# A change to a kernel

A Trainium2 kernel in raw Bass. Each change is traced through the code before it is run; then its result is given, and at the end why.

## The inputs

From the reference program:

~~~python
D_MODEL = 2048
BATCH = 1
SEQ = 256
DEPTH = 1
GRID_W = 64
D_ATTN = D_MODEL // 2
HEAD_DIM = 128
N_ATTN_HEADS = D_ATTN // HEAD_DIM
WIN_R = 8
WIN_C = 16
D_REC = D_MODEL - D_ATTN
REC_BLOCKS = 8
REC_BLOCK_W = D_REC // REC_BLOCKS
CONV_W = 4
C_RG = 8.0
D_IN_PROJ = 3 * D_ATTN + 2 * D_REC
D_FF = -(-8 * D_MODEL // (3 * 256)) * 256
D_PLE = 256
EPS = 1e-6
NEG_INF = -1e9
GLA_HEADS = 4
GLA_DK = 64
GLA_DV = 128
GLA_GATE_RANK = 16
GLA_TAU = 16.0
GLA_CHUNK = 64
DIL_HEADS = 12
DIL_PATTERNS = ((128, 1), (512, 4), (2048, 16))
ROPE_THETA = 500000.0
ROPE_DIM = HEAD_DIM // 4
MASK_VALUE = -1e30
PEER_HEADS = 8
PEER_NKEYS = 128
PEER_NEXPERTS = PEER_NKEYS * PEER_NKEYS
PEER_QDIM = 256
PEER_TOPK = 16
PEER_TOKEN_BLOCK = 128
GLA_QK_W = GLA_HEADS * GLA_DK
GLA_V_W = GLA_HEADS * GLA_DV
DIL_W = DIL_HEADS * HEAD_DIM
MIX_W = GLA_V_W + DIL_W
IN_SPLITS = (GLA_QK_W, GLA_QK_W, GLA_V_W, GLA_GATE_RANK, GLA_GATE_RANK, GLA_V_W, DIL_W, DIL_W, DIL_W)
IN_W = sum(IN_SPLITS)
def setup_inputs(seed=0):
    out = dict(first_inputs(seed))
    for name, value in second_inputs(seed + 1).items():
        if name != "x":
            out[name + "_2"] = value
    return out
def setup_inputs(seed=0):
    import zlib
    import numpy as np
    out = dict(_drawn_inputs(seed))
    spreads = {}
    factors = {'rpb': 4.123,
     'b_rg_a': 8.0,
     'b_rg_i': 8.0,
     'g_attn_out': 3.862,
     'g_rec_out': 3.746,
     'g_mix_post': 2.938,
     'g_ffn_pre': 3.043,
     'g_ffn_post': 3.99,
     'g_ple_pre': 7.586,
     'g_ple_post': 4.067,
     'norm1_g_2': 5.567,
     'gla_up_f_2': 3.262,
     'gla_bias_f_2': 6.991,
     'gla_up_b_2': 3.577,
     'gla_bias_b_2': 7.076,
     'gla_out_g_2': 25.692,
     'q_norm_g_2': 8.0,
     'k_norm_g_2': 8.0,
     'norm2_g_2': 33.68}
    for name, (base, spread) in spreads.items():
        noise = np.random.default_rng([zlib.crc32(name.encode()), seed]).standard_normal(out[name].shape)
        drawn = base * np.exp(spread * noise) if base else spread * noise
        out[name] = jnp.asarray(drawn.astype(out[name].dtype))
    for name, factor in factors.items():
        out[name] = (out[name] * factor).astype(out[name].dtype)
    return out
~~~

## The kernel

This version passes the check below. Parts that the changes do not touch are left out, as marked.

~~~python
import numpy as np
import concourse.bass as bass
from concourse import mybir
from contextlib import ExitStack
F32 = mybir.dt.float32
F32R = mybir.dt.float32r
U32 = mybir.dt.uint32
BF16 = mybir.dt.bfloat16
ALU = mybir.AluOpType
ACT = mybir.ActivationFunctionType
AX = mybir.AxisListType
P = 128
T = 256
TT = T // P
D = 2048
# ... lines 16 to 26 left out
NKEY = 128
PIECE = 1024
STAGES = [("in1", 80), ("out1", 32), ("ffn", 176), ("down", 88), ("gate", 36), ("in2", 96),
          ("out2", 32), ("query", 32), ("peer_down", 256), ("peer_up", 256)]
ROUND0, _n = {}, 0
for _name, _pieces in STAGES:
    ROUND0[_name] = _n // 4
# ... lines 34 to 36 left out
def after(name, pieces):
    return 4 * ROUND0[name] + pieces
# ... lines 39 to 46 left out
for _name, _w in [("ident", 128), ("iota", 128), ("ones", 128), ("cos", 32), ("sin", 32),
# ... lines 48 to 51 left out
def shape_constants():
# ... lines 53 to 59 left out
    put("iota", np.broadcast_to(lane, (P, P)))
    half = 16
    inv = np.float32(500000.0) ** (-np.arange(half, dtype=np.float32) / np.float32(half))
    ang = (np.arange(T, dtype=np.float32)[:, None] * inv[None, :]).astype(np.float32)
    put("cos", np.cos(ang).reshape(TT, P, half).transpose(1, 0, 2))
    put("sin", np.sin(ang).reshape(TT, P, half).transpose(1, 0, 2))
# ... lines 66 to 79 left out
def build(nc, stream, cols, cons, band, dil, x, rpb, w_gates, gains, p_t, w_gd, up_fb,
          qk_gain, qk_cols, sub_keys, spill, out):
    ctx = ExitStack()
    with ctx:
        def sem(name):
            return ctx.enter_context(nc.semaphore(name))
        base = -(-nc.sbuf_base // 32) * 32
        ctx.enter_context(nc.sbuf_tensor("whole", [P, (nc.sbuf_top - nc.sbuf_base - 32) // 4], F32))
        def place(name, shape, at, dt=F32):
            return nc.alloc_sbuf_tensor_at(name, shape, dt, offset=base + at)
        cons_sb = place("cons_sb", [P, NCONS], 0)
        cols_sb = place("cols_sb", [P, NCOLS], NCONS * 4)
        X_AT = 8032
        STATS = 320
        small = place("small", [P, STATS], X_AT - 4 * STATS)
        rbc = place("rbc", [P, T], 4608)
# ... lines 96 to 106 stand in the diff
        xx = place("xx", [P, KB, 2, T], X_AT, F32R)
        xh, xl = xx[:, :, 0, :], xx[:, :, 1, :]
        raw = place("raw", [P, 4, PIECE], RING_AT)
        hi = place("hi", [P, 4, PIECE], RING_AT + 16384, F32R)
        lo = place("lo", [P, 2, PIECE], RING_AT + 32768, F32R)
# ... lines 112 to 120 left out
        ident, ones, iota = con("ident"), con("ones"), con("iota")
        def st(i, n=1):
            return small[:, i:i + n]
        ps = ctx.enter_context(nc.psum_tensor("ps", [P, 8, 512], F32))
        loaded = [sem(f"loaded{k}") for k in range(4)]
        hi_done, unit_used, half_used = sem("hi_done"), sem("unit_used"), sem("half_used")
        lo_done = [sem(f"lo_done{k}") for k in range(4)]
        free_d, free_a = sem("free_d"), sem("free_a")
        x_hi, x_lo = sem("x_hi"), sem("x_lo")
        dch, ach = sem("dve_chain"), sem("act_chain")
        got_ident, got_cols, got_const, got_wg, got_bias, got_gain = (sem(n) for n in (
            "got_ident", "got_cols", "got_const", "got_gate_weights", "got_bias", "got_gain"))
        idle_set = sem("idle_set")
        got_ple, got_in2 = sem("got_ple"), sem("got_in2")
        yg_summed, yg_ready = sem("yg_summed"), sem("yg_ready")
        got_x = [sem(f"got_x{c}") for c in range(4)]
        rx_done, dg_done, rr_done, rbc_done = (sem(n) for n in (
            "rx_done", "diagonal_done", "rows_done", "rbc_done"))
        gate_raw = sem("gate_raw")
        spilled, got_h = sem("spilled"), sem("got_h")
        h_new, ss_done, ms_done, rms_done, xn_done, tr_done = (sem(n) for n in (
            "h_new", "ss_done", "ms_done", "rms_done", "xn_done", "tr_done"))
        conv_done, gates_done, tanh_done, decay_done, z_done, sqrt_done = (
            sem(n) for n in ("conv_done", "gates_done", "tanh_done", "decay_done", "z_done",
                             "sqrt_done"))
        soft_e, soft_c = sem("soft_e"), sem("soft_c")
        at_s, at_b, at_m, at_e, at_p, at_t, at_c, at_o, at_f = (sem(n) for n in (
            "scores_done", "bias_added", "max_done", "exp_done", "probs_ready", "probs_turned",
            "probs_copied", "heads_done", "heads_copied"))
        mo_sq, mo_sum, mo_ms, mo_rt, mo_ready = (sem(n) for n in (
            "mo_sq", "mo_sum", "mo_ms", "mo_rt", "mo_ready"))
        scan_done, mo_made = sem("scan_done"), sem("mo_made")
        act_post, prod_done = sem("act_post"), sem("prod_done")
        p_hi, p_lo = sem("p_hi"), sem("p_lo")
        sig_done, ple_free, pz_squared = sem("sig_done"), sem("ple_free"), sem("pz_squared")
        hid_hi = sem("hid_hi")
        first_done, h_half = sem("first_done"), sem("h_half")
        gate_summed, up_summed, down_summed = (sem(n) for n in (
            "gate_summed", "up_summed", "down_summed"))
        out_stored = sem("out_stored")
        g_pe, g_dve, g_act = sem("gla_pe"), sem("gla_dve"), sem("gla_act")
        qk_reduced, qk_ms, qk_rt, qk_ready, q_turned, k_turned, q_copied, k_copied = (
            sem(n) for n in ("qk_reduced", "qk_ms", "qk_rt", "qk_ready",
                             "q_turned", "k_turned", "q_copied", "k_copied"))
        got_dil, got_keys = sem("got_dil"), sem("got_keys")
        lists_read = sem("lists_read")
        key_scores, route_m, route_e, route_ready, route_turned, routed = (
# ... lines 168 to 173 stand in the diff
        fin_done = sem("fin_done")
        block = ctx.enter_context(nc.Block())
        XRW = 260
        def xr(n):
            return ps[:, 4 + n % 4, 0:XRW]
# ... lines 179 to 194 left out
        bias = place("bias", [P, HEADS1, TT, T], W_AT + 16384)
# ... lines 196 to 214 left out
        SS, MS, RT, RI = 0, 2, 4, 6
        SSP = 8
        NM, SM, SI = 16, 24, 32
        LAMW = 40
        CSP = 104
# ... lines 220 to 226 left out
        RX, EPSX, RXS = 314, 316, 318
        BUILD = [0, 2, 3, 4, 6]
        assert RXS + 2 <= STATS
# ... lines 230 to 263 left out
        keys_t = place("keys_t", [P, KB, NKEY], W2_AT + 16384)
        sc_rest = place("sc_rest", [P, 32, NKEY], W2_AT + 24576)
# ... lines 266 to 268 left out
        R_AT = W2_AT + 40960
        top = place("top", [P, 32, 16], R_AT)
        top_u = place("top_u", [P, 32, 16], R_AT + 2048, U32)
        best = place("best", [P, 16, 16], R_AT + 6144)
        pos = place("pos", [P, 16, 16], R_AT + 7168, U32)
# ... lines 274 to 280 stand in the diff
        RSUM = 296
        gm = place("gm", [P, NKEY, T], W_AT)
        GATE0 = 48
        GROUPS = T // HOTS
        iota_ps = ps[:, 7, 0:P]
# ... lines 286 to 292 stand in the diff
        class Chain:
            def __init__(self, eng, s):
                self.eng, self.s, self.n, self.reg, self.per, self.k = eng, s, 0, None, 0, 0
            def value(self):
                return self.n if self.reg is None else self.reg * self.per + (self.n + self.k)
            def inc(self, ins):
                if self.reg is None:
                    self.n += 1
                else:
                    self.k += 1
                ins.then_inc(self.s, 1)
            def wait(self):
                self.eng.wait_ge(self.s, self.value())
            def link(self, ins):
                self.inc(ins)
                self.wait()
            def enter(self, reg, per):
                self.reg, self.per, self.k = reg, per, 0
            def leave(self, times):
                assert self.k == self.per, (self.k, self.per)
# ... lines 313 to 321 left out
        def inc_at(d, c, half):
            nth = 1 if (d, c) in ((0, 2), (1, 1)) else 0
            return ps[:, 4 + c % 2 + 2 * nth, half * T:(half + 1) * T]
# ... lines 325 to 332 left out
        def _(sp):
# ... lines 334 to 338 left out
            with sp.Fori(1, ROUNDS) as i:
# ... lines 340 to 350 left out
        def _(pool):
            def take_lo(i, k, first):
                pool.wait_ge(hi_done, i * 4 + (k + 1))
                for half, used in enumerate((half_used, unit_used)):
                    if not (first and k < 2):
                        pool.wait_ge(used, i * 4 + (k - 1))
                    n = slice(half * NCH, (half + 1) * NCH)
                    nc.gpsimd.tensor_tensor(lo[:, k % 2, n], raw[:, k, n],
                                            hi[:, k, n].bitcast(F32), ALU.subtract)\
# ... lines 360 to 362 left out
            with pool.Fori(1, ROUNDS) as i:
# ... lines 364 to 366 left out
        def _(act):
# ... lines 368 to 373 left out
            def take_hi(i, k, first=False):
                if isinstance(i, int) and (i, k) in ahead:
                    return
                act.wait_ge(loaded[k], i * 16 + 16)
                if not first:
                    act.wait_ge(unit_used, i * 4 + (k - 3))
                nc.scalar.activation(hi[:, k, :], raw[:, k, :], ACT.Copy).then_inc(hi_done, 1)
# ... lines 381 to 384 left out
            def x_split(n, gain, *kbs):
                for kb in kbs:
                    act.wait_ge(tr_done, 16 * n + kb + 1)
                    nc.scalar.activation(xh[:, kb, :], tr_slot(kb % 8), ACT.Copy,
                                         scale=col(gain, kb)).then_inc(x_hi, 1)
# ... lines 390 to 400 left out
            def x_root(n):
# ... lines 402 to 406 left out
                for tt in range(TT):
                    ins = nc.scalar.activation(st(RT + tt), st(SSP + 4 * tt + 3), ACT.Sqrt,
                                               scale=1.0 / D, bias=st(MS + tt))
# ... lines 410 to 437 left out
            nc.scalar.activation(st(LAMW, 16), st(LAMW, 16), ACT.Exp, scale=-1.0).then_inc(soft_e, 1)
            act.dma_start(wg[:], w_gates).then_inc(got_wg, 16)
            act.dma_start(band_sb[:], band).then_inc(got_wg, 16)
            def tanh_group(g, n):
# ... lines 442 to 447 left out
                nc.scalar.activation(to, ps[:, 4 + n // 2, (n % 2) * T:(n % 2) * T + T], ACT.Tanh,
                                     scale=0.5, bias=st(BA2 + 16 * which + 8 * z + n))\
                    .then_inc(tanh_done, 1)
            def decay(z, n):
# ... lines 452 to 455 left out
                nc.scalar.activation(t[:, n, :], th_a[:, z, n, :], ACT.Tanh, scale=st(CSP + c),
                                     bias=st(CSP + c)).then_inc(ach, 1)
                chain.n += 1
                chain.wait()
                nc.scalar.activation(th_a[:, z, n, :], th_a[:, z, n, :], ACT.Exp,
                                     scale=st(CSP + 16 + c), bias=st(CSP + 16 + c))\
# ... lines 462 to 473 left out
            def bias_load():
                act.wait_ge(gates_done, 4)
                act.dma_start(bias[:], rpb).then_inc(got_bias, 16)
            def attend(n0, heads, slots, times):
                s_sb, p_sb_, pt = slots
                def exps(h):
                    n = n0 + h
                    act.wait_ge(at_m, n + 1)
                    for qt in range(TT):
                        if times is None:
                            ins = nc.scalar.activation(
                                p_sb_[:, h % 2, qt, :], s_sb[:, h % 2, qt, :], ACT.Exp,
                                bias=st(NM + 2 * (h % 4) + qt),
                                accum_out=st(SM + 2 * (h % 4) + qt))
                        else:
                            ins = nc.scalar.activation(
                                p_sb_[:, h % 2, qt, :], s_sb[:, h % 2, qt, :], ACT.Exp,
                                bias=st(NM + 2 * (h % 4) + qt))
# ... lines 492 to 505 left out
            def mo_split(branch):
                src, to, kb0 = ((xc, xrec[:, :, 0, :], 8), (attn_t, xh, 0))[branch]
                for n in range(8):
                    act.wait_ge(mo_ready, 2 + n // 2 if branch else 1)
                    nc.scalar.activation(to[:, n, :], src[:, n, :], ACT.Copy,
                                         scale=col("g_mo", kb0 + n)).then_inc(x_hi, 1)
# ... lines 512 to 576 left out
            def post_root(n, squared, value):
                act.wait_ge(act_post, 2 * n + 1)
                act.wait_ge(squared, value)
                for tt in range(TT):
                    ins = nc.scalar.activation(st(RT + tt), st(SSP + 4 * tt + 3), ACT.Sqrt,
                                               scale=1.0 / D, bias=st(MS + tt))
# ... lines 583 to 629 left out
            def sigmoids(c):
# ... lines 631 to 635 left out
                for tt in range(TT):
                    nc.scalar.activation(sig[:, c % 2, tt, :], ps[:, 2 * PLE[c % 2] + tt, :],
                                         ACT.Sigmoid, scale=st(RX + tt)).then_inc(sig_done, 1)
# ... lines 639 to 671 left out
            def log_sigmoid_parts():
                act.wait_ge(g_pe, 2)
                for m in range(4):
                    ins = nc.scalar.activation(g1[:, m, :], tr_slot(4 + m), ACT.Abs,
                                               bias=col("gla_b", m))
                chain.link(ins)
                chain.link(nc.scalar.activation(g1[:], g1[:], ACT.Exp, scale=-1.0))
                nc.scalar.activation(g1[:], g1[:], ACT.Ln, bias=1.0).then_inc(g_act, 1)
# ... lines 680 to 682 left out
            def decays():
# ... lines 684 to 689 left out
                nc.scalar.activation(g4[:], g4[:], ACT.Exp, scale=1.0 / 16).then_inc(g_act, 1)
            def silu_r():
                act.wait_ge(unit_used, after("in2", 24))
                act.wait_ge(rx_done, 4)
                for tt in range(TT):
                    ins = nc.scalar.activation(sra[:, tt, :], ps[:, 2 + tt, :], ACT.Silu,
                                               scale=st(RX + tt))
# ... lines 697 to 716 left out
            def q_copy(group):
                for h in range(4 * group, 4 * group + 4):
                    act.wait_ge(q_turned, h + 1)
                    nc.scalar.activation(q_t2[:, h, :], qk_slot("q", h), ACT.Copy,
                                         scale=qkc[:, 0:1]).then_inc(q_copied, 1)
            def gla_hi():
                for kb in range(4):
                    act.wait_ge(g_pe, 8 + kb)
                    nc.scalar.activation(xg[:, kb, 0, :], tr_slot(kb), ACT.Copy,
                                         scale=col("g_gla", kb)).then_inc(x_hi, 1)
# ... lines 727 to 736 left out
            for u in range(ATT0 + 4):
                take_hi(ROUND0["in2"] + u // 4, u % 4)
                for f, *a in tasks.get(u, []):
                    f(*a)
            def att_hi(s):
                u = ATT0 + s
                if s < ATT_PIECES:
                    take_hi(ROUND0["in2"] + u // 4, u % 4)
# ... lines 745 to 761 left out
            with act.Fori(4, 8) as i:
                for k in range(4):
                    take_hi(i + ROUND0["out2"], k)
            for c in range(3):
                x_squares(4, c)
            take_ahead(ROUND0["query"], 0, 1)
# ... lines 768 to 772 left out
            for k in range(4):
                take_hi(ROUND0["query"] + 2, k)
            with act.Fori(3, 8) as i:
                for k in range(4):
                    take_hi(i + ROUND0["query"], k)
            act.wait_ge(spilled, 16)
            def expert_gelu(j):
                if isinstance(j, int) and j >= GATE0:
                    act.wait_ge(down_summed, j + 1)
                    n, v = gated_before(j), expert_sum(j)
                else:
                    act.wait_ge(down_summed, j + 1)
                    n = 0
                    v = gm[:, j, :] if isinstance(j, int) else \
                        gm[:, bass.ds(j, 1), :].rearrange("p a t -> p (a t)")
                if n:
                    ins = nc.scalar.activation(v[:, 0:n], v[:, 0:n], ACT.Gelu_apprx_tanh)
                if n < T:
                    to = gm[:, j, n:T] if isinstance(j, int) else \
                        gm[:, bass.ds(j, 1), :].rearrange("p a t -> p (a t)")
# ... lines 793 to 799 stand in the diff
                    if not (first and 2 * half < behind):
                        expert_gelu(j0 + (2 * half - behind))
                    for k in range(2, 4):
                        take_hi(r + half, k)
                    if not (first and 2 * half + 1 < behind):
                        expert_gelu(j0 + (2 * half + 1 - behind))
            gelu_rounds(0, r0, 2, True)
            with act.Fori(1, 7) as i:
                gelu_rounds(i * 4, i * 2 + r0, 2)
            act.wait_ge(route_m, 1)
            nc.scalar.activation(route[:, 2, :], route[:, 2, :], ACT.Exp).then_inc(route_e, 1)
            with act.Fori(7, GATE0 // 4) as i:
# ... lines 812 to 817 stand in the diff
            act.wait_ge(gated_done, GROUPS)
            def hidden_hi(i, k, half=0):
                j = i * 4 + (k - half * NKEY)
                h = gm[:, j, :] if isinstance(j, int) else \
                    gm[:, bass.ds(j, 1), :].rearrange("p a t -> p (a t)")
                nc.scalar.activation(hg_h[:, k, :], h, ACT.Copy).then_inc(hh_done, 1)
            take_ahead(r0, 0, 1)
            act.wait_ge(unit_used, after("peer_down", 255))
# ... lines 826 to 832 left out
            def up_round(i, half=0):
                for k in range(4):
                    act.wait_ge(unit_used, i * 4 + after("peer_up", k - 3))
                    hidden_hi(i, k, half)
                    take_hi(i + r0, k)
            act.wait_ge(act_gated, 127 - GATE0)
            with act.Fori(1, 32) as i:
                up_round(i)
            with act.Fori(32, 64) as i:
                up_round(i, half=1)
        @block.vector
        def _(dve):
# ... lines 845 to 847 left out
            def x_rest(n, gain, *kbs):
                for kb in kbs:
                    dve.wait_ge(x_hi, 16 * BUILD[n] + kb + 1)
                    V.scalar_tensor_tensor(out=xl[:, kb, :], in0=tr_slot(kb % 8),
                                           scalar=col(gain, kb), in1=xh[:, kb, :].bitcast(F32),
                                           op0=ALU.mult, op1=ALU.subtract).then_inc(x_lo, 1)
            def x_scale(n, rows):
                dve.wait_ge(ss_done, 8 * n + 8)
                link(V.tensor_reduce(st(SS, 2), st(SSP, 8).rearrange("p (a b) -> p a b", a=2),
                                     AX.X, ALU.add))
# ... lines 858 to 872 left out
            def rows_of(m):
                return rbc[:].unsqueeze(1).to_broadcast([P, m, T])
# ... lines 875 to 884 left out
            def block_sum(b, to):
# ... lines 886 to 889 left out
                return V.tensor_reduce(to, both_sums(b % 4), AX.X, ALU.add)
# ... lines 891 to 923 left out
            chain.wait()
# ... lines 925 to 927 left out
            def z_step(z, between=()):
# ... lines 929 to 938 left out
                chain.wait()
# ... lines 940 to 948 left out
                chain.wait()
# ... lines 950 to 962 left out
            def scan(z):
# ... lines 964 to 975 left out
                chain.wait()
# ... lines 977 to 1000 left out
            def attend(n0, heads, slots, bias_of, times):
                s_sb, p_sb_, pt = slots
                def first(h):
# ... lines 1004 to 1007 left out
                    if times is None:
# ... lines 1009 to 1015 left out
                        chain.wait()
# ... lines 1017 to 1023 left out
                def second(h):
# ... lines 1025 to 1027 left out
                    if times is not None:
# ... lines 1029 to 1033 left out
                        chain.wait()
# ... lines 1035 to 1068 left out
            def mo_lo(branch, blocks):
                src, to, kb0 = ((xc, xrec, 8), (attn_t, xx, 0))[branch]
                for n in blocks:
                    dve.wait_ge(mo_ready, 2 + n // 2 if branch else 1)
                    dve.wait_ge(x_hi, 16 + 8 * branch + n + 1)
                    V.scalar_tensor_tensor(out=to[:, n, 1, :], in0=src[:, n, :],
                                           scalar=col("g_mo", kb0 + n),
                                           in1=to[:, n, 0, :].bitcast(F32), op0=ALU.mult,
                                           op1=ALU.subtract).then_inc(x_lo, 1)
            first, second = attend(0, HEADS1, at1, lambda h: bias[:, h], None)
            chain.wait()
            banded(0)
            qk_copy(2)
            chain.wait()
# ... lines 1083 to 1087 left out
            chain.wait()
# ... lines 1089 to 1093 left out
            for h in range(2, HEADS1):
# ... lines 1095 to 1098 left out
                chain.wait()
# ... lines 1100 to 1134 left out
            def post_chunks(name, n):
# ... lines 1136 to 1144 left out
                chain.wait()
            def post(n, frees, gain, rows, last_chunk=False):
# ... lines 1147 to 1168 left out
                if last_chunk:
                    chain.wait()
# ... lines 1171 to 1179 left out
            def hidden(f, s, first=False):
# ... lines 1181 to 1204 left out
                V.tensor_tensor(hid_l[:, bass.ds(f, 1), :].rearrange("p a t -> p (a t)")
# ... lines 1206 to 1208 left out
                                ALU.subtract).then_inc(free_d, 1)
# ... lines 1210 to 1218 left out
            for c in range(4):
                if c:
                    dve.wait_ge(pz_squared, c)
                    chain.wait()
# ... lines 1223 to 1233 left out
            chain.wait()
            dve.wait_ge(g_act, 1)
            V.tensor_tensor(wgd_l[:], wgd[:], wgd_h[:].bitcast(F32), ALU.subtract).then_inc(g_dve, 1)
# ... lines 1237 to 1250 left out
            chain.wait()
# ... lines 1252 to 1258 left out
            chain.wait()
# ... lines 1260 to 1274 left out
            def turn_gains():
# ... lines 1276 to 1281 left out
                chain.wait()
            def qk_mean(c):
# ... lines 1284 to 1291 left out
                chain.wait()
# ... lines 1293 to 1295 left out
            def qk_normalise(c):
# ... lines 1297 to 1306 left out
                chain.wait()
# ... lines 1308 to 1316 left out
                chain.wait()
# ... lines 1318 to 1322 left out
                chain.wait()
                chain.inc(V.tensor_tensor(x1, rope_t[:, 0], rope_t[:, 1], ALU.subtract))
                V.tensor_tensor(x2, rope_t[:, 2], rope_t[:, 3], ALU.add).then_inc(qk_ready, 1)
                chain.wait()
# ... lines 1327 to 1355 left out
            def states(d):
                dve.wait_ge(g_pe, 5 + d)
                for n in range(3):
# ... lines 1359 to 1374 left out
                    if n < 2:
                        chain.wait()
# ... lines 1377 to 1413 left out
            for kb in range(4):
                dve.wait_ge(x_hi, 80 + kb + 1)
                V.scalar_tensor_tensor(out=xg[:, kb, 1, :], in0=tr_slot(kb), scalar=col("g_gla", kb),
                                       in1=xg[:, kb, 0, :].bitcast(F32), op0=ALU.mult,
                                       op1=ALU.subtract).then_inc(x_lo, 1)
            k_copy(2)
            n_copy(8, lambda tt: vn[:, tt, 0:NCH])
            def head_out2(h):
                dve.wait_ge(x_hi, 80 + 4 + h + 1)
                V.tensor_tensor(xq[:, h, 1, :], ps[:, 7, 0:T], xq[:, h, 0, :].bitcast(F32),
                                ALU.subtract).then_inc(x_lo, 1)
# ... lines 1425 to 1447 left out
            chain.wait()
# ... lines 1449 to 1477 left out
            def early_sums(*js):
                for j in js:
                    dve.wait_ge(unit_used, after("peer_down", 2 * j + 2))
                    V.tensor_reduce(gm[:, j, :], both_sums(j % 4), AX.X, ALU.add)\
                        .then_inc(down_summed, 1)
            for tt in range(TT):
# ... lines 1484 to 1488 left out
                chain.wait()
                for r in lists:
# ... lines 1491 to 1493 left out
                    if r % 16 == 15:
                        early_sums(12 * tt)
# ... lines 1496 to 1498 left out
                chain.wait()
                early_sums(12 * tt + 1)
                for r in lists:
                    chain.inc(V.max_index(top_u[:, r, 8:16], top[:, r, 8:16], sc_rest[:, r, :]))
                if tt == 0:
                    early_sums(*range(2, 12))
            chain.wait()
            early_sums(14)
# ... lines 1507 to 1510 left out
            link(V.tensor_tensor(cand_v, pairs_ps[:, :, 0, :].unsqueeze(3).to_broadcast([P, 16, 16, 16]),
                                 pairs[:, :, 1, :].unsqueeze(2).to_broadcast([P, 16, 16, 16]),
                                 ALU.add))
            link(V.tensor_copy(top_i, top_u[:]))
            early_sums(15)
            for r in range(16):
                chain.inc(V.max(best[:, r, 0:8], cand[:, r, :]))
            chain.wait()
            early_sums(16)
            for r in range(16):
# ... lines 1521 to 1523 left out
                if r % 8 == 7:
                    early_sums(17 + r // 8)
            chain.wait()
            for r in range(16):
                chain.inc(V.max(best[:, r, 8:16], cand_rest[:, r, :]))
            chain.wait()
            early_sums(19)
            for r in range(16):
                chain.inc(V.max_index(pos[:, r, 8:16], best[:, r, 8:16], cand_rest[:, r, :]))
            early_sums(20)
            V.tensor_tensor(route[:, 2, :].rearrange("p (n k) -> p n k", k=16), best[:],
                            best[:, :, 0:1].to_broadcast([P, 16, 16]), ALU.subtract)\
                .then_inc(route_m, 1)
            chain.wait()
# ... lines 1538 to 1542 left out
            early_sums(21)
            for c in range(2):
                link(V.tensor_tensor(pick[:], pos_f[:, c, :].unsqueeze(2).to_broadcast([P, 256, 16]),
                                     iota[:, 0:16].unsqueeze(1).to_broadcast([P, 256, 16]),
                                     ALU.is_equal))
                early_sums(22 + 3 * c)
                pv = pick[:].rearrange("p (n k) a -> p n k a", k=16)
                link(V.tensor_tensor(pv, pv, keys_i[:, :, c, :].unsqueeze(2).to_broadcast(
                    [P, 16, 16, 16]), ALU.mult))
                early_sums(23 + 3 * c)
                link(V.tensor_reduce(route[:, c, :], pick[:], AX.X, ALU.add))
                early_sums(24 + 3 * c)
            dve.wait_ge(route_e, 1)
            gates_v = route[:, 2, :].rearrange("p (n k) -> p n k", k=16)
            link(V.tensor_reduce(st(RSUM, 16), gates_v, AX.X, ALU.add))
            link(V.reciprocal(st(RSUM, 16), st(RSUM, 16)))
            V.tensor_tensor(gates_v, gates_v, st(RSUM, 16).unsqueeze(2).to_broadcast([P, 16, 16]),
                            ALU.mult).then_inc(route_ready, 1)
            early_sums(*range(28, 40))
            dve.wait_ge(route_turned, 1)
            link(V.tensor_copy(iota_ps, iota))
# ... lines 1564 to 1591 stand in the diff
                n = gated_before(j)
                dve.wait_ge(free_a, 68 + j)
                dve.wait_ge(gated_done, n // HOTS)
                V.tensor_tensor(gm[:, j, 0:n], expert_sum(j)[:, 0:n], gm[:, j, 0:n], ALU.mult)\
                    .then_inc(act_gated, 1)
            def block_sums(j):
                dve.wait_ge(unit_used, after("peer_down", 2 * j + 2))
                if j >= GATE0 + 2:
                    dve.wait_ge(free_a, 66 + j)
                    dve.wait_ge(act_gated, max(j - 2 - GATE0, 0))
                V.tensor_reduce(expert_sum(j), both_sums(j % 4), AX.X, ALU.add)\
# ... lines 1603 to 1615 stand in the diff
                    gm[:, bass.ds(p + k, 1), :].rearrange("p a t -> p (a t)")
# ... lines 1617 to 1630 stand in the diff
                block_sums(j)
                gate_block(j)
            hidden_lo(0, 2)
            hidden_lo(0, 3)
            chain.wait()
            with dve.Fori(1, 32) as i:
                for k in range(4):
                    hidden_lo(i * 4, k)
            def hidden_lo_again(i, k):
                dve.wait_ge(hh_done, i * 4 + (k + 1))
                V.tensor_tensor(hg_l[:, k, :], gm[:, bass.ds(i * 4 + (k - NKEY), 1), :].rearrange(
                    "p a t -> p (a t)"), hg_h[:, k, :].bitcast(F32), ALU.subtract)\
# ... lines 1643 to 1647 left out
            with dve.Fori(32, 34) as i:
# ... lines 1649 to 1654 left out
            with dve.Fori(34, 64) as i:
# ... lines 1656 to 1661 left out
        def _(pe):
# ... lines 1663 to 1665 left out
                M.matmul(out_ap, a[0], b[1], start=False, stop=False)
                return M.matmul(out_ap, a[1], b[0], start=False, stop=stop)
            def ready(i, k, half):
                pe.wait_ge(lo_done[k], i * 2 + (half + 1))
            def pair(i_, b_, w_h, w_l, first, last):
# ... lines 1671 to 1679 stand in the diff
                        kb = 8 * half + j
                        w = [m[:, s, j * P:(j + 1) * P] for m, s in ((hi, k), (lo, k % 2))]
                        ins = pair(kb, bank, *w, kb == 0, kb == KB - 1)
                        if j == 3:
                            ins.then_inc(half_used, 1)
                        if j == 7:
                            ins.then_inc(unit_used, 1)
# ... lines 1687 to 1689 left out
            def first_blocks(i, n, rows, freed=0):
# ... lines 1691 to 1706 left out
                if rows is not None:
                    pe.wait_ge(got_const, 16)
                    pe.wait_ge(dg_done, rows + 1)
                    for tt in range(TT):
                        ins = plain(ps[:, 4, tt * P:(tt + 1) * P], ones, dg[:, tt, :], True, True)
# ... lines 1712 to 1730 left out
            def n_chunk(i, pair, norm=None, between=None, at=4):
                for q in range(8):
                    if norm is not None:
                        turn_for(norm, q)
                    if between and q == at:
                        between()
# ... lines 1737 to 1750 left out
            def plain(out_ap, a, b, start, stop, **kw):
                return M.matmul(out_ap, a, b, start=start, stop=stop, **kw)
# ... lines 1753 to 1758 left out
            def gates(g):
# ... lines 1760 to 1781 left out
            def sums(branch):
# ... lines 1783 to 1975 left out
            def gla_out():
                pe.wait_ge(g_dve, 8)
                for tt in range(TT):
                    for h in range(4):
                        bank, at_ = 4 + 2 * tt + h % 2, (h // 2) * P
# ... lines 1981 to 1986 left out
                        for c in (2 * tt, 2 * tt + 1):
                            for d in range(2):
# ... lines 1989 to 1991 left out
                                half = slice(64 * (c % 2), 64 * (c % 2) + 64)
# ... lines 1993 to 2019 left out
            for n in range(9):
# ... lines 2021 to 2025 left out
                n_chunk(r0 + 2 + 2 * n, n % 2, between=None if n else decay_inputs, at=1)
# ... lines 2027 to 2047 left out
            def att_piece(s):
                u = ATT0 + s
                i, k = ROUND0["in2"] + u // 4, u % 4
# ... lines 2051 to 2081 left out
            r0 = ROUND0["out2"]
# ... lines 2083 to 2088 left out
            first_blocks(ROUND0["query"], 4, None)
            for b in range(4, KB):
                pe.wait_ge(free_d, 92 + b - 3)
                t_block(ROUND0["query"] + b // 2, 2 * (b % 2), b % 4)
            def scores_of_keys(tt):
                for r in range(16):
                    ins = plain(ps[:, 4 + r // 4, (r % 4) * P:(r % 4 + 1) * P],
                                qry_t[:, r, tt * P:(tt + 1) * P], keys_t[:, r, :], True, True)
                ins.then_inc(key_scores, 1)
            pe.wait_ge(free_d, 108)
# ... lines 2099 to 2110 stand in the diff
                down_blocks(i)
            pe.wait_ge(lists_read, 16)
            scores_of_keys(1)
            with pe.Fori(3, 10) as i:
                down_blocks(i)
            pe.wait_ge(route_ready, 1)
            for k in range(3):
                for tt in range(TT):
                    ins = M.transpose(ps[:, 4 + k, tt * P:(tt + 1) * P],
                                      route[:, k, tt * P:(tt + 1) * P], ident)
# ... lines 2121 to 2142 stand in the diff
                for n in range(2):
                    ready(i + r0, k, n)
                    if first and half == 0:
                        pe.wait_ge(down_summed, 127 + n)
                    for tt in range(TT):
                        ins = exact(ps[:, 4 * half + 2 * tt + n, :],
# ... lines 2149 to 2153 left out
            r0 = ROUND0["peer_up"]
            for k in range(4):
                up_piece(0, k, 0, first=k == 0)
            with pe.Fori(1, 31) as i:
# ... lines 2158 to 2163 left out
            with pe.Fori(33, 63) as i:
# ... lines 2165 to 2183 left out
def lay_out(x, p, g_mix_pre, w_in, rpb, conv_w, conv_b, w_rg_a, b_rg_a, w_rg_i, b_rg_i, lam,
# ... lines 2185 to 2194 left out
    down = peer_down_2[0].reshape(P, NKEY, 2, 8, P).transpose(1, 2, 4, 3, 0)
    up = peer_up_2[0].reshape(P, NKEY, 2, PIECE).transpose(2, 1, 0, 3)
# ... lines 2197 to 2213 left out
    assert stream.shape[0] == PIECES
# ... lines 2215 to 2263 left out
~~~

## The check

Each version is built for the chip and then run in the instruction-level simulator with its race detector on. The run must end, and the outputs must be finite and agree with the reference within bounds. A version can fail by a data race, a semaphore race, a deadlock, NaN or inf, wrong values, a read of memory that it has not written, or a refusal by the build. The simulator fills memory that was never written with NaN and refuses most reads of bytes that still belong to an earlier tile. The race detector takes semaphore waits and drains, with what follows from them, as order. Queue order serves between TensorE's matmuls and transposes, except in the row-tile case below; on another engine it does not order a compute instruction's write after an earlier compute instruction's read, whatever the distance. It also counts as data races, when nothing orders them, two engines on one PSUM bank and 32-partition quadrant, reads included; two matmuls from different row tiles of one tiling mode into one bank and quadrant; and two Pool instructions in which different Q7 cores both read or both write the same 16 partitions, the cores being counted from each operand's start partition. A wait on an engine's compute instruction covers its earlier compute instructions. Most reads of SBUF or PSUM bytes last written under another tensor's name are refused, padding included.

## Change 1, to the kernel above

~~~diff
--- before.py
+++ after.py
@@ -96,11 +96,11 @@
         dg = place("dg", [P, TT, P], 5632)
         assert (NCONS + NCOLS) * 4 <= 4608 and 5632 + 1024 <= X_AT - 4 * STATS
         i_t, j_t = (place(n, [P, T], 1024 * k) for k, n in enumerate(("i_t", "j_t")))
-        gate_t = place("gate_t", [P, T, 3], 2048, BF16)
-        HOTS = 4
-        hot_i = place("hot_i", [P, HOTS, P], 3584, BF16)
-        hot_j = place("hot_j", [P, HOTS, 3, P], 3584 + 256 * HOTS, BF16)
-        assert 3584 + 1024 * HOTS <= X_AT
+        gate_t = place("gate_t", [P, T, 2], 2048, F32R)
+        HOTS = 2
+        hot_i = place("hot_i", [P, HOTS, P], 4096, F32R)
+        hot_j = place("hot_j", [P, HOTS, 2, P], 4096 + 512 * HOTS, F32R)
+        assert 4096 + 1536 * HOTS <= X_AT
         RING_AT = X_AT + 32768
         W_AT = RING_AT + 40960
         assert base + W_AT + 131072 <= nc.sbuf_usable_end, (base, nc.sbuf_usable_end)
@@ -168,6 +168,7 @@
             sem(n) for n in ("key_scores", "route_m", "route_e", "route_ready", "route_turned",
                              "routed"))
         hot_done, gmat_done = sem("hot_done"), sem("gmat_done")
+        hot_i_done = sem("hot_i_done")
         act_gated = sem("act_gated")
         gate_split = sem("gate_split")
         gated_done, hh_done, hl_done = sem("gated_done"), sem("hh_done"), sem("hl_done")
@@ -274,7 +275,6 @@
         pos_a = place("pos_a", [P, 16, 16], R_AT + 8192, U32)
         pos_b = place("pos_b", [P, 16, 16], R_AT + 9216, U32)
         route = place("route", [P, 3, 256], R_AT + 12288)
-        gate_rest = place("gate_rest", [P, T], R_AT + 10240)
         top_ps = ps[:, 4, :].rearrange("p (n k) -> p n k", k=16)
         top_i = ps[:, 5, :].rearrange("p (n k) -> p n k", k=16)
         pos_f = ps[:, 6, :].rearrange("p (c n) -> p c n", c=2)
@@ -286,7 +286,7 @@
         def tokens_of(m):
             return slice(HOTS * m, HOTS * m + HOTS)
         def gated_before(j):
-            return HOTS * min(max(j - GATE0, 0), GROUPS)
+            return min(2 * HOTS * max(j - GATE0, 0), T)
         hg_h = place("hg_h", [P, 4, T], X_AT, F32R)
         hg_l = place("hg_l", [P, 4, T], X_AT + 4096, F32R)
         hx_end = place("hx_end", [P, TT, D], X_AT + 8192)
@@ -793,7 +793,24 @@
                     ins = nc.scalar.activation(to, v[:, n:T], ACT.Gelu_apprx_tanh)
                 ins.then_inc(free_a, 1)
             r0 = ROUND0["peer_down"]
+            take_plain = take_hi
+            def hot_rows(m):
+                if m:
+                    act.wait_ge(gmat_done, m)
+                for n in range(HOTS):
+                    t = HOTS * m + n
+                    chain.inc(nc.scalar.activation(hot_i[:, n, :], iota_ps, ACT.Abs,
+                                                   scale=-1.0, bias=i_t[:, t:t + 1]))
+                chain.wait()
+                nc.scalar.activation(hot_i[:], hot_i[:].bitcast(F32), ACT.Relu, scale=-1.0, bias=1.0)\
+                    .then_inc(hot_i_done, 1)
+            def take_and_rows(r, k):
+                take_hi(r, k)
+                m = 4 * (r - ROUND0["peer_down"]) + k - 2 * GATE0 - 3
+                if 0 < m < GROUPS:
+                    hot_rows(m)
             def gelu_rounds(j0, r, behind=1, first=False):
+                take_hi = take_and_rows if behind == 1 else take_plain
                 for half in range(2):
                     for k in range(2):
                         take_hi(r + half, k)
@@ -812,6 +829,7 @@
                 gelu_rounds(i * 4, i * 2 + r0, 2)
             expert_gelu(GATE0 - 2)
             act.wait_ge(routed, 1)
+            hot_rows(0)
             for i in range(GATE0 // 4, 32):
                 gelu_rounds(i * 4, i * 2 + r0)
             r0 = ROUND0["peer_up"]
@@ -1564,28 +1582,19 @@
             V.tensor_copy(i_t[:], ps[:, 4, 0:T])
             V.tensor_copy(j_t[:], ps[:, 5, 0:T])
             V.tensor_copy(gate_t[:, :, 0], ps[:, 6, 0:T]).then_inc(gate_split, 1)
-            for part in range(2):
-                dve.wait_ge(gate_split, 2 * part + 1)
-                V.tensor_tensor(gate_rest[:], gate_rest[:] if part else ps[:, 6, 0:T],
-                                gate_t[:, :, part], ALU.subtract).then_inc(gate_split, 1)
-                dve.wait_ge(gate_split, 2 * part + 2)
-                V.tensor_copy(gate_t[:, :, part + 1], gate_rest[:])\
-                    .then_inc(gate_split if part == 0 else routed, 1)
-                early_sums(40 + part)
+            dve.wait_ge(gate_split, 1)
+            V.tensor_tensor(gate_t[:, :, 1], ps[:, 6, 0:T], gate_t[:, :, 0].bitcast(F32),
+                            ALU.subtract).then_inc(routed, 1)
             dve.wait_ge(routed, 1)
-            early_sums(*range(42, GATE0))
             def one_hots(m):
                 if m:
                     dve.wait_ge(gmat_done, m)
-                chain.inc(V.tensor_tensor(
-                    hot_i[:], iota_ps.unsqueeze(1).to_broadcast([P, HOTS, P]),
-                    i_t[:, tokens_of(m)].unsqueeze(2).to_broadcast([P, HOTS, P]), ALU.is_equal))
                 for n in range(HOTS):
                     t = HOTS * m + n
                     ins = V.scalar_tensor_tensor(
-                        out=hot_j[:, n], in0=iota_ps.unsqueeze(1).to_broadcast([P, 3, P]),
+                        out=hot_j[:, n], in0=iota_ps.unsqueeze(1).to_broadcast([P, 2, P]),
                         scalar=j_t[:, t:t + 1],
-                        in1=gate_t[:, t, :].unsqueeze(2).to_broadcast([P, 3, P]),
+                        in1=gate_t[:, t, :].bitcast(F32).unsqueeze(2).to_broadcast([P, 2, P]),
                         op0=ALU.is_equal, op1=ALU.mult)
                 ins.then_inc(hot_done, 1)
             def gate_block(j):
@@ -1603,13 +1612,16 @@
                     .then_inc(down_summed, 1)
             def gate_tokens(m):
                 dve.wait_ge(gmat_done, m + 1)
-                j = GATE0 + m + 1
+                j = GATE0 + m // 2 + 1
                 dve.wait_ge(free_a, 67 + j)
-                gates = ps[:, 4 + m % 2, :].rearrange("p (t j) -> p t j", j=P)
+                parts = ps[:, 4 + m % 2, :].rearrange("p (t a j) -> p t a j", t=HOTS, j=P)
+                both = parts.rearrange("p t a j -> p t j a")
+                chain.inc(V.tensor_reduce(parts[:, :, 0, 0:j], both[:, :, 0:j], AX.X, ALU.add))
+                v = gm[:, j:NKEY, tokens_of(m)].rearrange("p j t -> p t j")
+                V.tensor_reduce(v, both[:, :, j:NKEY], AX.X, ALU.add)
+                chain.wait()
                 v = gm[:, 0:j, tokens_of(m)].rearrange("p j t -> p t j")
-                chain.inc(V.tensor_tensor(v, gates[:, :, 0:j], v, ALU.mult))
-                v = gm[:, j:NKEY, tokens_of(m)].rearrange("p j t -> p t j")
-                V.tensor_copy(v, gates[:, :, j:NKEY]).then_inc(gated_done, 1)
+                V.tensor_tensor(v, parts[:, :, 0, 0:j], v, ALU.mult).then_inc(gated_done, 1)
             def hidden_lo(p, k):
                 dve.wait_ge(hh_done, p + (k + 1))
                 h = gm[:, k, :] if isinstance(p, int) else \
@@ -1617,14 +1629,18 @@
                 V.tensor_tensor(hg_l[:, k, :], h, hg_h[:, k, :].bitcast(F32), ALU.subtract)\
                     .then_inc(hl_done, 1)
             one_hots(0)
-            for m in range(GROUPS):
-                block_sums(GATE0 + m)
-                if m + 1 < GROUPS:
-                    one_hots(m + 1)
-                if m:
-                    gate_block(GATE0 + m)
-                gate_tokens(m)
-            for j in range(GATE0 + GROUPS, NKEY):
+            one_hots(1)
+            for b in range(GROUPS // 2):
+                block_sums(GATE0 + b)
+                if 2 * b + 2 < GROUPS:
+                    one_hots(2 * b + 2)
+                if b:
+                    gate_block(GATE0 + b)
+                gate_tokens(2 * b)
+                if 2 * b + 3 < GROUPS:
+                    one_hots(2 * b + 3)
+                gate_tokens(2 * b + 1)
+            for j in range(GATE0 + GROUPS // 2, NKEY):
                 if j == NKEY - 1:
                     hidden_lo(0, 0)
                     hidden_lo(0, 1)
@@ -1671,9 +1687,11 @@
                 M.matmul(ps[:, b_, :], w_h, xx[:, i_].rearrange("p a t -> p (a t)"), start=first,
                          stop=False)
                 return M.matmul(t_bank(b_), w_l, xh[:, i_, :], start=False, stop=last)
-            def t_block(i, k0, bank):
+            def t_block(i, k0, bank, between=None):
                 for half in range(2):
                     k = k0 + half
+                    if half and between:
+                        between()
                     for j in range(8):
                         if j % 4 == 0:
                             ready(i, k, j // 4)
@@ -2099,12 +2117,13 @@
             pe.wait_ge(got_keys, 16)
             scores_of_keys(0)
             r0 = ROUND0["peer_down"]
-            def down_blocks(i, after_block=None):
+            def down_blocks(i, gates_at=None):
                 for j in range(4):
                     pe.wait_ge(down_summed, i * 4 + (j - 3))
-                    t_block(i * 2 + (r0 + j // 2), 2 * (j % 2), j)
-                    if after_block:
-                        after_block(i, j)
+                    t_block(i * 2 + (r0 + j // 2), 2 * (j % 2), j,
+                            (lambda j=j: gates_at(i, j, 0)) if gates_at else None)
+                    if gates_at:
+                        gates_at(i, j, 1)
             for j in range(4):
                 t_block(r0 + j // 2, 2 * (j % 2), j)
             with pe.Fori(1, 3) as i:
@@ -2121,22 +2140,22 @@
             ins.then_inc(route_turned, 1)
             with pe.Fori(10, GATE0 // 4) as i:
                 down_blocks(i)
-            def gates_of(i, j):
-                m = i * 4 + (j - GATE0)
+            def gates_of(i, j, half):
+                m = i * 8 + (2 * (j - GATE0) + half)
                 pe.wait_ge(hot_done, m + 1)
+                pe.wait_ge(hot_i_done, m + 1)
                 if not isinstance(m, int) or m >= 2:
                     pe.wait_ge(gated_done, m - 1)
                 for n in range(HOTS):
-                    for part in range(3):
-                        ins = plain(ps[:, 4 + j % 2, n * P:(n + 1) * P], hot_i[:, n, :],
-                                    hot_j[:, n, part, :], part == 0, part == 2)
+                    ins = plain(ps[:, 4 + half, 2 * n * P:2 * (n + 1) * P], hot_i[:, n, :],
+                                hot_j[:, n].rearrange("p a j -> p (a j)"), True, True)
                 ins.then_inc(gmat_done, 1)
             pe.wait_ge(routed, 1)
             g0 = GATE0 // 4
             down_blocks(g0, gates_of)
-            with pe.Fori(g0 + 1, g0 + GROUPS // 4) as i:
+            with pe.Fori(g0 + 1, g0 + GROUPS // 8) as i:
                 down_blocks(i, gates_of)
-            with pe.Fori(g0 + GROUPS // 4, 32) as i:
+            with pe.Fori(g0 + GROUPS // 8, 32) as i:
                 down_blocks(i)
             def up_piece(i, k, half, first=False, last=False):
                 pe.wait_ge(hl_done, i * 4 + (k + 1))
~~~

### Trace

1. The hunks in order.
- Layout: `gate_t` becomes [P, 256, 2] F32R at 2048, `HOTS` goes from 4 to 2, `hot_i` is F32R at 4096, `hot_j` is F32R [P, 2, 2, P] at 5120.
- Semaphore `hot_i_done` is added.
- `gate_rest` is removed.
- `gated_before` now counts `2 * HOTS` tokens per block, capped at T.
- ACT gains `hot_rows` (Abs from `iota_ps` into `hot_i`, then Relu) and `take_and_rows`; `gelu_rounds` selects between two forms of `take_hi`.
- ACT calls `hot_rows(0)` after its `routed` wait.
- DVE: the three-part gate split becomes two parts; `early_sums(40 + part)` and `early_sums(*range(42, GATE0))` go; `one_hots` no longer makes `hot_i`.
- `gate_tokens`: a reduce over two parts, in PSUM banks 4 and 5.
- DVE main loop: two groups per block.
- PE: `t_block` gets `between`, `down_blocks` gets `gates_at`, and `gates_of` issues one 256-column matmul per token.

2. Layout. `i_t` and `j_t` take bytes 0 to 2048. `gate_t` is 256*2*4 = 2048 bytes, ending at 4096. `hot_i` is 2*128*4 = 1024 bytes, ending at 5120. `hot_j` is 2*2*128*4 = 2048 bytes, ending at 7168. The assertion gives 4096 + 3072 = 7168 <= 8032. `small` begins at 8032 - 1280 = 6752, so the tail of `hot_j` lies over its entries 0 to 103. `RSUM` at 296 begins at byte 7936 and `RX` at 314 lies higher, so neither is overlaid. The old `hot_j` ended at 7680, so no new byte of `small` is touched. Closed.

3. The gate split. `V.tensor_copy(gate_t[:, :, 0], ps[:, 6, 0:T]).then_inc(gate_split, 1)` is followed by a wait for 1, then by a subtract that reads bank 6 and part 0 and increments `routed`. `routed` reaches 1, and DVE, ACT and PE each wait for 1. Is `gate_rest` still read in a printed line? Its only printed uses were in the removed loop. The subtract has one PSUM tensor and one SBUF tensor, so the limit of one PSUM input per VectorE instruction is kept. Closed.

4. What else went with that removed block? Before the change `early_sums` served j = 0 to 47: 0 to 11 during the first list pass, 12 and 13 in the second, 14, 15, 16, 17 and 18, 19, 20, 21, 22 to 27, 28 to 39, then 40 and 41 in the split loop and 42 to 47 after it. Each call waits on `unit_used`, reduces into `gm[:, j, :]` and increments `down_summed`. The last surviving call is `early_sums(*range(28, 40))`, after which `down_summed` is 40. Does another line make sums 40 to 47? The next producer is `block_sums(GATE0 + b)`, which starts at 48. The hunk has 19 new lines and all are printed between the copies and `def gate_block`, so nothing is hidden inside it.

5. PE against that count. `with pe.Fori(10, GATE0 // 4) as i: down_blocks(i)` runs i = 10 and 11, with `pe.wait_ge(down_summed, i * 4 + (j - 3))`.
- i = 10: j = 0 waits 37, j = 1 waits 38, j = 2 waits 39, j = 3 waits 40. All are met.
- i = 11: j = 0 waits 41. The value is 40, so PE stops here.
PE is therefore before `pe.wait_ge(routed, 1)` and before the first `gates_of`, and `gmat_done` stays at 0.

6. DVE at the same time. After `routed` it calls `one_hots(0)`, which has no wait, then `one_hots(1)`, which does `dve.wait_ge(gmat_done, 1)`. `gmat_done` is incremented only in `gates_of`, which PE first reaches in block 48. DVE stops there, before `block_sums(48)`, the next line able to raise `down_summed`. Even if DVE got that far, `block_sums(48)` waits for `unit_used` at `after("peer_down", 98)`, while PE stands at block 44. The cycle is PE on `down_summed` >= 41, and DVE on `gmat_done` >= 1.

7. ACT. `expert_gelu(j)` waits `down_summed` >= j + 1. In the loop over i = 7 to 11 the blocks lag by 2, so i = 10 covers blocks 38 to 41. Block 40 waits for 41 and stops ACT. `expert_gelu(GATE0 - 2)` would need 47, and `hot_rows(0)` comes after it, so it is never issued. No other engine can break the cycle: Pool only makes `lo`, and the loads only follow ring use.

8. ACT's new rows, considered apart from the stall. `hot_rows` reads `iota_ps`, which is `ps[:, 7, 0:P]`, on ACT. `one_hots` reads the same bank and quadrants on DVE. `hot_rows(0)` and `one_hots(0)` are both released by `routed`, and no printed line orders one after the other. The Trainium skill's PSUM page says ScalarE and VectorE reads of one bank and quadrant collide, reads against reads included. So a bank conflict would follow if both were reached, but step 7 shows that ACT does not reach its side.

9. `gates_of`. In block 48 m is 0 and 1, in block 49 m is 2 and 3, and in block 111 m is 126 and 127; the range g0 to g0 + 16 covers 16 * 4 * 2 = 128 groups. The output `ps[:, 4 + half, 256 * n : 256 * n + 256]` stays within one bank of 512 fp32. The two matmuls each use `start=True`; the second clears bits but not data, and neither accumulates, so the values stand. In `gate_tokens`, j = 48 + m // 2 + 1 runs from 49 to 112. `gated_before(112)` is min(4*64, 256) = 256, which agrees with 64 blocks of 4 tokens.

10. `take_and_rows`. For round r and piece k, m = 4*(r - r0) + k - 99. Round 24 with k = 3 gives 0 and is excluded, because `hot_rows(0)` is called directly; round 25 with k = 0 gives 1. Each later piece gives the next m, up to 127. Inside `take_and_rows`, `take_hi` is the outer function, so there is no recursion. Closed. Operands: Abs reads PSUM with an SBUF per-partition bias, which ACT permits. Nothing in these lines forces a build refusal.

11. Weighing. The missing sums 40 to 47 are met first and on every schedule: three engines stop with `down_summed` at 40. The bank-7 conflict of step 8 lies behind that stop. The forecast is a deadlock, with PE at block 44 waiting for `down_summed` 41 and DVE in `one_hots(1)` waiting for `gmat_done` 1.

Verdict before the run: it deadlocks (chance of passing: 3 in 100).

### Result

The version deadlocked.

~~~text
DeadlockException: Deadlock detected!
simulate(): machine quiescent with 45 timeline(s) still parked — deadlock:
  core 0 I-15650: parked on SemWait { wait: SyncWait { sync_type: semaphore, id: 109, ant_name: Some("lo_done2"), wait_mode: sem_ge_reg, wait_value: None, wait_reg: Some("PE_tmp_15608") }, receive_overhead_ns: 29 }
  c
~~~

## Trying a fix

Step 4 found it: sums 40 to 47 lost their `early_sums` calls. Step 7's ACT stop at block 40 withholds piece 86, so PE parks on `lo_done2` at block 43; the message is cut there. Repair: restore the sums and mend step 8's hidden bank-7 conflict with an SBUF row.

~~~diff
--- before.py
+++ after.py
@@ -101,5 +101,6 @@
         hot_i = place("hot_i", [P, HOTS, P], 4096, F32R)
         hot_j = place("hot_j", [P, HOTS, 2, P], 4096 + 512 * HOTS, F32R)
-        assert 4096 + 1536 * HOTS <= X_AT
+        iota_row = place("iota_row", [P, P], 4096 + 1536 * HOTS)
+        assert 4096 + 1536 * HOTS + 4 * P <= X_AT
         RING_AT = X_AT + 32768
         W_AT = RING_AT + 40960
@@ -800,5 +801,5 @@
                 for n in range(HOTS):
                     t = HOTS * m + n
-                    chain.inc(nc.scalar.activation(hot_i[:, n, :], iota_ps, ACT.Abs,
+                    chain.inc(nc.scalar.activation(hot_i[:, n, :], iota_row[:], ACT.Abs,
                                                    scale=-1.0, bias=i_t[:, t:t + 1]))
                 chain.wait()
@@ -1584,7 +1585,9 @@
             V.tensor_copy(gate_t[:, :, 0], ps[:, 6, 0:T]).then_inc(gate_split, 1)
             dve.wait_ge(gate_split, 1)
+            V.tensor_copy(iota_row[:], iota_ps)
             V.tensor_tensor(gate_t[:, :, 1], ps[:, 6, 0:T], gate_t[:, :, 0].bitcast(F32),
                             ALU.subtract).then_inc(routed, 1)
             dve.wait_ge(routed, 1)
+            early_sums(*range(40, GATE0))
             def one_hots(m):
                 if m:
~~~

Sums 40 to 47 need only PE blocks before `gates_of`, so `down_summed` reaches 48 before `one_hots(1)` waits. `iota_row` takes bytes 7168 to 7680, which the old `hot_j` also used, and its copy precedes the `routed` increment that ACT awaits. ACT then leaves bank 7 to DVE. The remaining risks are the in-place PSUM reduce, left-out uses of `small`, and F32R accuracy; the recounted group waits close. Chance of passing: 80 in 100.

The patched version stopped with an error in the simulator.

~~~text
RuntimeError: an output partially overlaps an input of the same instruction, and the engine reads and writes as it goes rather than reading the whole input first, so it would read bytes it has already written. Use disjoint tensors, an exact alias, or a layout whose writes trail its reads.
~~~

### A second try, on top of the first

The deadlock is gone, and a fault that it hid now shows. The message names no instruction, but says that an output partly overlaps an input. The printed line that does so is the first reduce of `gate_tokens`: it writes `parts[:, :, 0, 0:j]` while reading both parts of the same columns through `both[:, :, 0:j]`. The output is half of the input bytes, so neither disjoint nor an exact alias. The second reduce goes to `gm`, and the multiply aliases `v` exactly. This repair uses a disjoint place for 2 x 112 sums. Banks 4 and 5 are filled by the next gates; bank 7 holds only `iota_ps` in columns 0 to 127, so columns 128 to 383 serve. That place is reused by every group, so the new write must wait for the previous multiply, counted by `gated_done`.

~~~diff
--- before.py
+++ after.py
@@ -1620,10 +1620,12 @@
                 parts = ps[:, 4 + m % 2, :].rearrange("p (t a j) -> p t a j", t=HOTS, j=P)
                 both = parts.rearrange("p t a j -> p t j a")
-                chain.inc(V.tensor_reduce(parts[:, :, 0, 0:j], both[:, :, 0:j], AX.X, ALU.add))
+                sums = ps[:, 7, P:P + HOTS * P].rearrange("p (t j) -> p t j", j=P)
+                dve.wait_ge(gated_done, m)
+                chain.inc(V.tensor_reduce(sums[:, :, 0:j], both[:, :, 0:j], AX.X, ALU.add))
                 v = gm[:, j:NKEY, tokens_of(m)].rearrange("p j t -> p t j")
                 V.tensor_reduce(v, both[:, :, j:NKEY], AX.X, ALU.add)
                 chain.wait()
                 v = gm[:, 0:j, tokens_of(m)].rearrange("p j t -> p t j")
-                V.tensor_tensor(v, parts[:, :, 0, 0:j], v, ALU.mult).then_inc(gated_done, 1)
+                V.tensor_tensor(v, sums[:, :, 0:j], v, ALU.mult).then_inc(gated_done, 1)
             def hidden_lo(p, k):
                 dve.wait_ge(hh_done, p + (k + 1))
~~~

The sums now land in columns that the reduce does not read, and the wait for `gated_done` at m is met by the m multiplies already issued, so it cannot stall. During the gate groups the printed lines leave bank 7 to DVE alone, since ACT reads `iota_row`. The main risk is that left-out `expert_sum` places data in bank 7, though the old `iota_ps` reads beside ACT's Gelu make that unlikely. F32R accuracy is untried. Chance of passing: 80 in 100.

The patched version passed the check.

The runs confirm that the restored sums end the deadlock and that the disjoint `sums` clears the overlap error. They do not show that `iota_row` was needed, since no run tested it alone; the patched version was not run on a chip. It cures both shown faults and gives up no part of the change: ACT still makes `hot_i`. Free columns in bank 7 rested on the left-out `expert_sum`.

## Why change 1 failed

The deciding rule comes from the code: a wait needs an increment that can be reached without it. Before the change `early_sums(40 + part)` and `early_sums(*range(42, GATE0))` stood ahead of the first wait for `gmat_done`. The three engines would wait for ever on a chip too; not run there.

The second rule comes from the simulator's message: an output that partly overlaps an input of its instruction is refused, unless the layout makes the writes trail the reads; disjoint tensors and an exact alias are allowed. The simulator refused this reduce, although in element order each sum replaces a part that has already been read and no later sum reads it. The runs therefore show the refusal, and not a wrong value that a chip would give. Before the change `gate_tokens` multiplied straight from PSUM and had no reduce.

The trace in hindsight. The forecast of a deadlock was right. Step 4 decided it: sums 40 to 47 have no producer. Step 5 is false in "i = 11: j = 0 waits 41 ... PE stops here": ACT stops at `expert_gelu(40)` before pieces 2 and 3 of round 21, so PE parks at block 43 on `lo_done[2]`. Hence step 6's "PE stands at block 44" and "PE on `down_summed` >= 41", and step 11's "PE at block 44 waiting for `down_summed` 41", are false too: PE waits on `lo_done[2]`, and ACT is the one on 41. The trace read `gate_tokens` in steps 1 and 9 without noting that its first reduce writes into its own input. The failing version's run did not reach ACT's bank-7 read of step 8, so it leaves that clash open; the patched version has no such clash, because `hot_rows` reads `iota_row[:]`.

To carry over. When a change removes a block that also advances a counter such as `down_summed`, list every index it produced and check that another line makes each before the first wait that depends on it. Follow all engines to learn which wait is met first. Then read the new instructions behind that wait as well, and compare each output with its own inputs.
